# A change to a kernel

A Trainium2 kernel in Tile for eight cores. Each change is traced through the code before it is run; then its result is given, and at the end why.

## The inputs

From the reference program:

~~~python
D_MODEL = 2048
BATCH = 1
SEQ = 256
DEPTH = 1
SSM_EXPAND = 2
D_INNER = SSM_EXPAND * D_MODEL
SSM_HEAD_DIM = 64
SSM_HEADS = D_INNER // SSM_HEAD_DIM
SSM_GROUPS = 8
SSM_HEADS_PER_GROUP = SSM_HEADS // SSM_GROUPS
SSM_STATE = 128
SSM_CONV = 4
SSM_CHUNK = 256
D_XBC = D_INNER + 2 * SSM_GROUPS * SSM_STATE
ATTN_HEAD_DIM = 128
ATTN_HEADS = D_MODEL // ATTN_HEAD_DIM
D_ATTN = ATTN_HEADS * ATTN_HEAD_DIM
MOBA_BLOCK = 256
MOBA_TOPK = 3
MOBA_QCHUNK = 32
REL_BUCKETS = 32
REL_MAX_DIST = 128
D_FF = 5632
FFN_CONV = 3
EPS = 1e-6
IN_SPLITS = (D_INNER, D_XBC, SSM_HEADS, D_ATTN, D_ATTN, D_ATTN, 2 * D_MODEL)
D_IN_PROJ = sum(IN_SPLITS)
kernel_name = "hybrid_ssd_moba_convffn"
_drawn_inputs = setup_float32
def setup_float32(seed: int = 0) -> dict:
    key = jax.random.key(0)
    ks = jax.random.split(key, 24)
    f32 = jnp.float32
    def nrm(k, shape, scale):
        return jax.random.normal(k, shape, f32) * scale
    dt0 = jnp.exp(jax.random.uniform(ks[5], (DEPTH, SSM_HEADS), f32, math.log(1e-3), math.log(1e-1)))
    return {
        "x": nrm(ks[0], (BATCH, SEQ, D_MODEL), 1.0),
        "attn_norm_w": 1.0 + nrm(ks[1], (DEPTH, D_MODEL), 0.02),
        "w_in": nrm(ks[2], (DEPTH, D_MODEL, D_IN_PROJ), D_MODEL ** -0.5),
        "b_gate": nrm(ks[3], (DEPTH, 2 * D_MODEL), 0.02),
        "ssm_conv_w": nrm(ks[4], (DEPTH, SSM_CONV, D_XBC), SSM_CONV ** -0.5),
        "ssm_conv_b": nrm(ks[6], (DEPTH, D_XBC), 0.02),
        "ssm_dt_bias": dt0 + jnp.log(-jnp.expm1(-dt0)),
        "ssm_a_log": jnp.log(jax.random.uniform(ks[7], (DEPTH, SSM_HEADS), f32, 1.0, 16.0)),
        "ssm_d": 1.0 + nrm(ks[8], (DEPTH, SSM_HEADS), 0.1),
        "ssm_norm_w": 1.0 + nrm(ks[9], (DEPTH, D_INNER), 0.02),
        "q_norm_w": 1.0 + nrm(ks[10], (DEPTH, ATTN_HEAD_DIM), 0.02),
        "k_norm_w": 1.0 + nrm(ks[11], (DEPTH, ATTN_HEAD_DIM), 0.02),
        "rel_bias": nrm(ks[12], (REL_BUCKETS, ATTN_HEADS), 0.5),
        "w_ssm_out": nrm(ks[13], (DEPTH, D_INNER, D_MODEL), D_INNER ** -0.5),
        "w_attn_out": nrm(ks[14], (DEPTH, D_ATTN, D_MODEL), D_ATTN ** -0.5),
        "w_out": nrm(ks[15], (DEPTH, D_MODEL, D_MODEL), D_MODEL ** -0.5),
        "ffn_norm_w": 1.0 + nrm(ks[16], (DEPTH, D_MODEL), 0.02),
        "w_up": nrm(ks[17], (DEPTH, D_MODEL, 2 * D_FF), D_MODEL ** -0.5),
        "ffn_conv_w": nrm(ks[18], (DEPTH, FFN_CONV, 2 * D_FF), FFN_CONV ** -0.5),
        "ffn_conv_b": nrm(ks[19], (DEPTH, 2 * D_FF), 0.02),
        "w_down": nrm(ks[20], (DEPTH, D_FF, D_MODEL), D_FF ** -0.5),
    }
def setup_float32(seed=0):
    import zlib
    import numpy as np
    out = dict(_drawn_inputs(seed))
    spreads = {}
    factors = {'attn_norm_w': 3.18,
     'b_gate': 8.0,
     'ssm_conv_b': 3.889,
     'ssm_norm_w': 5.463,
     'q_norm_w': 8.0,
     'k_norm_w': 8.0,
     'ffn_norm_w': 4.356,
     'ffn_conv_b': 4.303,
     'ssm_d': 42.442}
    for name, (base, spread) in spreads.items():
        noise = np.random.default_rng([zlib.crc32(name.encode()), seed]).standard_normal(out[name].shape)
        drawn = base * np.exp(spread * noise) if base else spread * noise
        out[name] = __import__('jax').numpy.asarray(drawn.astype(out[name].dtype))
    for name, factor in factors.items():
        out[name] = (out[name] * factor).astype(out[name].dtype)
    return out
def setup_inputs():
    return {k: jnp.asarray(v).astype(jnp.bfloat16) for k, v in setup_float32(0).items()}
~~~

## The kernel

This version passes the check below. Parts that the changes do not touch are left out, as marked.

~~~python
import math
import ml_dtypes
import numpy as np
import concourse.bass as bass
from concourse import mybir
AX = ("core_a", "core_b", "hbm")
F32 = mybir.dt.float32
BF = mybir.dt.bfloat16
ACT = mybir.ActivationFunctionType
ALU = mybir.AluOpType
D = 2048
S = 256
KT = 16
NEG = -1e30
EPS = 1e-6
OFF_Z, OFF_X = 0, 4096
OFF_B, OFF_C = 8192, 9216
# ... lines 18 to 41 left out
def _consts():
# ... lines 43 to 48 left out
    sel = np.zeros((128, 8, 128), np.float32)
# ... lines 50 to 52 left out
    oh = np.zeros((128, 384), np.float32)
# ... lines 54 to 66 left out
def kernel(tc, ins, outs):
    nc = tc.nc
    V, A, P, T, SY = nc.vector, nc.scalar, nc.gpsimd, nc.tensor, nc.sync
# ... lines 70 to 72 left out
    d_big = nc.inline_tensor(c_big, name="c_big")
    d_f = nc.inline_tensor(c_f, name="c_f")
    ps_ = SY.partition_id()
    pp_ = P.partition_id()
    def cols(w, off, n, stride):
        return w[0][:, bass.ds(ps_ * stride + off, n)].rearrange("(k p) n -> p k n", p=128)
    from contextlib import ExitStack
    with ExitStack() as root:
        root.enter_context(tc.manual_schedule(engines={mybir.EngineType.PE, mybir.EngineType.Activation, mybir.EngineType.DVE, mybir.EngineType.Pool}))
        const = root.enter_context(tc.tile_pool(name="const", bufs=1))
        wts = root.enter_context(tc.tile_pool(name="wts", bufs=1))
        exch = root.enter_context(tc.tile_pool(name="exch", bufs=1))
        keep = root.enter_context(tc.tile_pool(name="keep", bufs=1))
        dram = root.enter_context(tc.tile_pool(name="dram", bufs=1, space=bass.MemoryType.DRAM))
        pmm = root.enter_context(tc.tile_pool(name="pmm", bufs=4, space=bass.MemoryType.PSUM))
        paux = root.enter_context(tc.tile_pool(name="paux", bufs=4, space=bass.MemoryType.PSUM))
        def mm_ps(name):
            return pmm.tile([128, 512], F32, tag="mm", name=name)
        def aux_ps(name, dt=F32):
            return paux.tile([128, 512 if dt == F32 else 1024], dt, tag="aux", name=name)
        ph1 = ExitStack()
        p1 = ph1.enter_context(tc.tile_pool(name="p1", bufs=1))
        p0 = ph1.enter_context(tc.tile_pool(name="p0", bufs=1))
        chain = []
        def after(inst, dep, why):
            tc.add_manual_dep(inst.ins, dep.ins.name, mybir.DependencyInfo(mybir.DependencyClass.Sync, mybir.DependencyReason.DATA), reason=why)
        def wdma(dst, src, depth=3):
            d = SY.dma_start(out=dst, in_=src)
            if len(chain) >= depth:
                after(d, chain[-depth], "bounded weight prefetch depth")
            chain.append(d)
            return d
        cbf = const.tile([128, 384], BF, name="cbf")
        A.dma_start(out=cbf[:], in_=d_bf[:, :])
        ident, ones, maskneg = cbf[:, 0:128], cbf[:, 128:256], cbf[:, 256:384]
        x = p0.tile([128, 2, D], BF, name="x", offset=0)
        xin = ins["x"][0].rearrange("(t p) n -> p t n", p=128)
        v1 = const.tile([16, 128], BF, name="v1")
        A.dma_start(out=v1[:], in_=ins["attn_norm_w"][0].rearrange("(k p) -> k p", p=128))
# ... lines 112 to 132 stand in the diff
        w_dt = const.tile([128, KT, 8], BF, name="w_dt")
        w_xs = wt(0, [128, KT, 512], "w_xs")
        w_b = wt(16384, [128, KT, 128], "w_b")
        w_c = wt(20480, [128, KT, 128], "w_c")
        w_z = wt(24576, [128, KT, 512], "w_z")
        w_q = wt(40960, [128, KT, 256], "w_q")
        w_k = wt(49152, [128, KT, 256], "w_k")
        w_v = wt(57344, [128, KT, 256], "w_v")
# ... lines 141 to 165 stand in the diff
        ssq = p1.tile([128, 2, 2], F32, name="ssq")
        rx = p1.tile([128, 2], F32, name="rx")
        junk = p0.tile([128, 2, 1024], BF, name="junk", offset=8192)
# ... lines 169 to 187 stand in the diff
        A.activation(junk[:, 0, :], x[:, 0, 1024:2048], ACT.Square, accum_out=ssq[:, 0, 1:2])
        A.activation(junk[:, 0, :], x[:, 1, 1024:2048], ACT.Square, accum_out=ssq[:, 1, 1:2])
# ... lines 190 to 227 stand in the diff
            V.tensor_scalar(rxl[:, t, :], ones_f, rx[:, t:t + 1], None, ALU.mult)
        e1s = exch.tile([128, 8, 4, S], BF, name="e1s", offset=0)
        e1a = exch.tile([128, 8, 2, S], BF, name="e1a", offset=16384)
        ctx1 = tc.collective(replica_groups=GROUPS, shared_outs=[e1s[:], e1a[:]], sems=2)
        cc = ctx1.__enter__()
        xsT = p1.tile([128, 4, S], BF, name="xsT")
        bcT = p1.tile([128, 2, S], BF, name="bcT")
        vav = const.tile([128, 40], F32, name="vav")
        cvw = lambda k, j: vav[:, 8 * k + j:8 * k + j + 1]
        cvb = lambda j: vav[:, 32 + j:33 + j]
        def proj(w, ps):
            for k in range(KT):
                T.matmul(ps, lhsT=w(k), rhs=hT[:, k, :], start=(k == 0), stop=(k == KT - 1))
        def conv_a(ps):
            u0 = p1.tile([128, S], F32, tag="u0", name="u0", bufs=4)
# ... lines 243 to 249 stand in the diff
            for sh in (1, 2, 3):
                V.scalar_tensor_tensor(acc[:, sh:S], u0[:, 0:S - sh], cvw(3 - sh, j), acc[:, sh:S], ALU.mult, ALU.add)
        pxs = [mm_ps(f"ps_xs{j}") for j in range(4)]
        for q in range(4):
# ... lines 254 to 281 stand in the diff
        dtA = p1.tile([128, 2, 8], F32, name="dtA")
        aneg = p1.tile([128, 8], F32, name="aneg")
        for t in range(2):
            V.scalar_tensor_tensor(dtr[:, t, :], pdt[:, 8 * t:8 * t + 8], rx[:, t:t + 1], dtb[:, 0, :], ALU.mult, ALU.add)
        V.scalar_tensor_tensor(dte[:], dtr[:], -1.0, dtr[:], ALU.mult, ALU.min)
# ... lines 287 to 330 stand in the diff
            for t in range(2):
                T.transpose(psp[:, 128 * t:128 * t + 128], spl[:, t, :], ident)
            V.tensor_copy(splT[:], psp[:, 0:S])
        def small_x(t):
            pxx = aux_ps(f"ps_X{t}", BF)
            for j in range(4):
                T.transpose(pxx[:, j * 128:(j + 1) * 128], xsT[:, j, t * 128:(t + 1) * 128], ident)
            for j in range(4):
                dst = xpad[:, t, j, :].rearrange("p (q e) -> p q e", q=4)[:, 0::3, :]
                src = pxx[:, j * 128:(j + 1) * 128].rearrange("p (q e) -> p q e", q=2)
                V.tensor_tensor(dst, src, dt[:, t, 2 * j:2 * j + 2].unsqueeze(2).to_broadcast([128, 2, 64]), ALU.mult)
        cbt = p1.tile([128, 384], BF, name="cbt")
        def small_cb():
            pcb = aux_ps("ps_cb")
            T.matmul(pcb[:, 0:256], lhsT=bcT[:, 0, 0:128], rhs=bcT[:, 1, :], start=True, stop=True)
            T.matmul(pcb[:, 256:384], lhsT=bcT[:, 0, 128:256], rhs=bcT[:, 1, 128:256], start=True, stop=True)
            V.tensor_copy(cbt[:], pcb[:, 0:384])
# ... lines 348 to 355 left out
        def small_tz():
            for h in range(2):
                V.tensor_copy(tabb[:, h, :], tab[:, h:h + 1].to_broadcast([128, 128]))
            for h in range(2):
                ptz = aux_ps(f"ps_tz{h}")
                T.matmul(ptz[:, 0:384], lhsT=tabb[:, h, :], rhs=oh, start=True, stop=True)
                V.tensor_copy(tz[:, h, :], ptz[:, 0:384])
            for h in range(2):
                P.dma_start(out=tzd[h].rearrange("(p n) -> p n", p=128), in_=tz[:, h, :])
            for h in range(2):
                P.dma_start(out=bt[:, h, :], in_=tzd[h, 127:127 + 128 * 383].rearrange("(p r) -> p r", r=383)[:, 0:256])
        def small_vc():
            pvc = aux_ps("ps_vc", BF)
            T.transpose(pvc[:, 0:4], vc[0:4, :], ident[0:4, 0:4])
            V.tensor_copy(nrw[:, 0:4], pvc[:, 0:4])
            V.tensor_copy(dcf[:], dcol[:])
            V.tensor_scalar(wbc[:, 0, :], qkb[:, 0, :], 128.0 ** -0.5, None, ALU.mult)
            V.tensor_copy(wbc[:, 1, :], qkb[:, 1, :])
        ex = p0.tile([128, 8, 384], BF, name="ex", offset=0)
        mx = p0.tile([128, 8, 384], BF, name="mx", offset=10240)
        def decay(h):
            pa = aux_ps(f"ps_al{h}")
            T.matmul(pa[:, 0:256], lhsT=sel[:, h * 128:(h + 1) * 128], rhs=splT[:], start=True, stop=False)
            T.matmul(pa[:, 0:128], lhsT=ident, rhs=maskneg, start=False, stop=True)
            T.matmul(pa[:, 256:384], lhsT=sel[:, h * 128:(h + 1) * 128], rhs=splT[:, 128:256], start=True, stop=False)
# ... lines 381 to 387 stand in the diff
        V.tensor_tensor(rx2[:], rx[:], rx[:], ALU.mult)
        V.tensor_scalar(rx2[:], rx2[:], 1.0 / 128, None, ALU.mult)
        qn = [p1.tile([128, 4, 128], F32, name=f"qn{t}") for t in range(2)]
        qhl = [p1.tile([128, 2, 4, 128], BF, name=f"qhl{t}") for t in range(2)]
        qkT = p1.tile([128, 2, 4, S], BF, name="qkT")
        vtok = p1.tile([128, 2, 256], BF, name="vtok")
        pqk = [None, None]
        def tokproj(t, w, ps):
            for k in range(KT):
                T.matmul(ps, lhsT=hT[:, k, t * 128:(t + 1) * 128], rhs=w[:, k, :], start=(k == 0), stop=(k == KT - 1))
        def qk_sq(t, h):
            A.activation(sqj[:], pqk[t][:, h * 128:(h + 1) * 128], ACT.Square, accum_out=qs[:, t, h:h + 1])
        def qk_norm(t):
            V.tensor_scalar(qs[:, t, :], qs[:, t, :], rx2[:, t:t + 1], EPS, ALU.mult, ALU.add)
            rsqrt(qs[:, t, :], qs[:, t, :], 4)
            V.tensor_scalar(qs[:, t, :], qs[:, t, :], rx[:, t:t + 1], None, ALU.mult)
            for h in range(4):
                V.scalar_tensor_tensor(qn[t][:, h, :], pqk[t][:, h * 128:(h + 1) * 128], qs[:, t, h:h + 1], wbc[:, h // 2, :], ALU.mult, ALU.mult)
            A.activation(qhl[t][:, 0], qn[t][:], ACT.Copy)
            V.tensor_tensor(qhl[t][:, 1], qn[t][:], qhl[t][:, 0], ALU.subtract)
# ... lines 408 to 417 left out
        def ssm_y(j):
            py = aux_ps(f"ps_y{j}")
            for q in range(2):
                h = 2 * j + q
                T.matmul(py[:, 0:256], lhsT=xpad[:, 0, j, q * 128:(q + 1) * 128], rhs=mx[:, h, 0:256], start=(q == 0), stop=False)
                T.matmul(py[:, 128:256], lhsT=xpad[:, 1, j, q * 128:(q + 1) * 128], rhs=mx[:, h, 256:384], start=False, stop=(q == 1))
            V.scalar_tensor_tensor(yz[:, j, :], xsT[:, j, :], dcf[:, j:j + 1], py[:, 0:256], ALU.mult, ALU.add)
            V.tensor_tensor(yz[:, j, :], yz[:, j, :], sz[:, j, :], ALU.mult)
            A.activation(ysq[:, j, :], yz[:, j, :], ACT.Square)
        sz = p1.tile([128, 4, S], BF, name="sz")
        pz = [mm_ps(f"ps_z{j}") for j in range(4)]
        def z_quarter(q):
            for j in range(4):
# ... lines 431 to 468 stand in the diff
                T.matmul(pyn[:, t:t + 1], lhsT=ysq[:, j, t * 128:(t + 1) * 128], rhs=ones[:, 0:1], start=(j == 0), stop=(j == 3))
# ... lines 470 to 491 stand in the diff
        for t in range(2):
            A.activation(vtok[:, t, :], pv[:, 256 * t:256 * t + 256], ACT.Copy, scale=rx[:, t:t + 1])
        gate = keep.tile([128, 2, 2, S], BF, name="gate")
        hbg = const.tile([128, 4], F32, name="hbg")
        fnc = const.tile([128, 2], F32, name="fnc")
        fnw = lambda j: fnc[:, j:j + 1]
        def small_vg():
            pvg = aux_ps("ps_vg", BF)
            T.transpose(pvg[:, 0:6], vg[:], ident[0:6, 0:6])
            V.tensor_scalar(hbg[:], pvg[:, 0:4], 0.5, None, ALU.mult)
            V.tensor_copy(fnc[:], pvg[:, 4:6])
        def gate_mm(b, m):
            ps = mm_ps(f"ps_g{b}{m}")
# ... lines 505 to 507 left out
            gr = p1.tile([128, S], F32, tag="u0", name="gr", bufs=4)
# ... lines 509 to 581 left out
        fcw = lambda k, j: vbv[:, 16 * k + j:16 * k + j + 1]
# ... lines 583 to 591 left out
        w_d0 = wt(63744, [128, 6, 6, 256], "w_d0")
        w_u0 = wt(82176, [128, 5, 1408], "w_u0")
        w_d1 = wt(0, [128, 2, 6, 256], "w_d1")
        kpn = lambda w: w[0].rearrange("(k p) n -> p k n", p=128)
        for q in range(4):
            wdma(w_so[:, 8 * q:8 * q + 8, :], kpn(ins["w_ssm_out"])[:, 8 * q:8 * q + 8, :])
        for q in range(2):
            wdma(w_ao[:, 8 * q:8 * q + 8, :], kpn(ins["w_attn_out"])[:, 8 * q:8 * q + 8, :])
        for q in range(2):
            wdma(w_o[:, 8 * q:8 * q + 8, :], kpn(ins["w_out"])[:, 8 * q:8 * q + 8, :])
        w_up = ins["w_up"]
        for (dst, k0, kn) in ((w_u0, 0, 3), (w_u0, 3, 2), (w_u1, 5, 3), (w_u1, 8, 3), (w_u1, 11, 3), (w_u1, 14, 2)):
            kb = 0 if dst is w_u0 else 5
            d = dst[:, k0 - kb:k0 - kb + kn, :]
            src = lambda off, n: w_up[0][:, bass.ds(ps_ * 704 + off, n)].rearrange("(k p) n -> p k n", p=128)[:, k0:k0 + kn, :]
            wdma(d[:, :, 0:704], src(0, 704))
# ... lines 608 to 617 stand in the diff
        e3 = [p2.tile([128, 8, 2, HV], BF, name=f"e3{i}") for i in range(2)]
        e3s = p2.tile([128, 8, 4], BF, name="e3s")
        ctx2 = tc.collective(replica_groups=GROUPS, shared_outs=[e2[0][:], e2[1][:], e3[0][:], e3[1][:], e3s[:]], sems=5)
        cc = ctx2.__enter__()
        ypay = [p2.tile([128, 2, HV], BF, name=f"ypay{i}") for i in range(2)]
        hpay = [p2.tile([128, 2, HV], BF, name=f"hpay{i}") for i in range(2)]
        spay = p2.tile([128, 4], BF, name="spay")
        x1 = keep.tile([128, 2, S], F32, name="x1")
        HB = "R p m f -> S p R m f"
        for hf in range(2):
            ts_ = slice(hf * HV, hf * HV + HV)
            pop = [mm_ps(f"ps_op{hf}{m}") for m in range(2)]
# ... lines 630 to 633 left out
            for m in range(2):
                for k in range(16):
                    T.matmul(pop[m][:, 128:256], lhsT=w_ao[:, k, m * 128:(m + 1) * 128], rhs=e1a[:, k // 2, k % 2, ts_], start=(k == 0), stop=(k == 15))
                t1 = p2.tile([128, HV], F32, tag="t1", name="t1", bufs=2)
                t2 = p2.tile([128, HV], F32, tag="t2", name="t2", bufs=2)
                V.tensor_tensor(t1[:], pop[m][:, 0:128], gate[:, 0, m, ts_], ALU.mult)
                V.tensor_tensor(t2[:], pop[m][:, 128:256], gate[:, 1, m, ts_], ALU.mult)
                V.tensor_tensor(ypay[hf][:, m, :], t1[:], t2[:], ALU.add)
            inc = cc.remote_dma_broadcast_einops(e2[hf][:], ypay[hf][:], remote_sem=cc.sems[hf], repeat=HB)
            cc.wait_inc(cc.sems[hf], inc, acquire=[e2[hf][:]])
        sqx = p2.tile([128, 2, S], BF, name="sqx")
        for hf in range(2):
            ts_ = slice(hf * HV, hf * HV + HV)
            for m in range(2):
                ps = mm_ps(f"ps_wo{hf}{m}")
# ... lines 649 to 658 stand in the diff
        for i in range(2):
            P.memset(apay[i][0][64:128, 0, :], 0.0)
        pb = p2.tile([128, 11, S + 2], F32, name="pb")
        P.memset(pb[:, :, 0:2], 0.0)
        rb = p2.tile([128, S], F32, name="rb")
# ... lines 664 to 666 left out
        def up_mm(hf, i):
            j = JO[i]
            ps = mm_ps(f"ps_u{hf}_{j}") if i % 2 == 0 else aux_ps(f"ps_u{hf}_{j}")
            for k in range(KT):
                lw = w_u0[:, k, j * 128:(j + 1) * 128] if k < 5 else w_u1[:, k - 5, j * 128:(j + 1) * 128]
                T.matmul(ps[:, 0:HV], lhsT=lw, rhs=e3[hf][:, k // 2, k % 2, :], start=(k == 0), stop=(k == KT - 1))
            return ps
        def up_post(hf, i, ps):
            j = JO[i]
            o = 2 + hf * HV
# ... lines 677 to 688 stand in the diff
                sg[j] = g
            elif j > 5:
                pc, sl = PIECE[j - 6]
                P.tensor_tensor(apay[hf][pc][:, sl, :], sg[j - 6][:], ua[:], ALU.mult)
                if j in (7, 10):
                    send_act(hf, pc)
            else:
                g = p2.tile([128, HV], F32, tag="sg", name="sg", bufs=4)
                A.activation(g[0:64, :], ua[0:64, :], ACT.Silu)
                up = p2.tile([128, HV], F32, tag="up5", name="up5", bufs=2)
                A.activation(up[0:64, :], ua[64:128, :], ACT.Copy)
                V.tensor_tensor(apay[hf][0][0:64, 0, :], g[0:64, :], up[0:64, :], ALU.mult)
        pend = []
        pend2 = []
        def drain(n_keep):
# ... lines 704 to 710 stand in the diff
            if i == 0:
                pq = aux_ps("ps_sx")
                for hf in range(2):
                    for m in range(2):
                        T.matmul(pq[:, hf:hf + 1], lhsT=sqx[:, m, hf * HV:hf * HV + HV], rhs=ones[:, 0:1], start=(m == 0), stop=(m == 1))
                V.tensor_copy(spay[:, 0:2], pq[:, 0:2])
                V.tensor_tensor(spay[:, 2:4], pq[:, 0:2], spay[:, 0:2], ALU.subtract)
# ... lines 718 to 722 left out
        ssx = p2.tile([128, 2], F32, name="ssx")
# ... lines 724 to 727 left out
        for t in range(2):
            V.tensor_scalar(rbl[:, t, :], ones_f, ssx[:, t:t + 1], None, ALU.mult)
        prb = aux_ps("ps_rb")
        for t in range(2):
            T.matmul(prb[:, t * 128:(t + 1) * 128], lhsT=rbl[:, t, :], rhs=ident_f, start=True, stop=True)
        A.activation(rb[:], prb[:, 0:S], ACT.Copy)
        def send_act(hf, pc):
            inc = cc.remote_dma_broadcast_einops(e4[hf][pc][:], apay[hf][pc][:], remote_sem=cc.sems[2 * hf + pc], repeat=HB)
            cc.wait_inc(cc.sems[2 * hf + pc], inc, acquire=[e4[hf][pc][:]])
        for i in range(6, 11):
            pend.append((0, i, up_mm(0, i)))
            drain(4)
        for i in range(11):
# ... lines 741 to 747 stand in the diff
            for m in range(2):
                T.matmul(po[:, m * 128:(m + 1) * 128], lhsT=x1[:, m, ts_], rhs=ident_f, start=(m == 0), stop=False)
            for pc in range(2):
                for r in range(8):
                    wd = w_d0[:, r] if r < 6 else w_d1[:, r - 6]
                    for j in range(6):
                        if PIECE[j][0] == pc:
                            n = 128 if j < 5 else 64
                            T.matmul(po[:, 0:256], lhsT=e4[hf][pc][0:n, r, PIECE[j][1], :], rhs=wd[0:n, j, :], start=False, stop=(pc == 1 and r == 7 and j == 4))
            ob = p2.tile([128, 256], BF, tag="ob", name="ob", bufs=2)
            A.activation(ob[:], po[:, 0:256], ACT.Copy)
            inc = cc.remote_dma_broadcast_einops(e5[hf][:], ob[:], remote_sem=cc.sems[4 + hf], repeat="R p f -> S p R f")
            cc.wait_inc(cc.sems[4 + hf], inc, acquire=[e5[hf][:]])
            SY.dma_start(out=out[0, ts_, :], in_=e5[hf][:].rearrange("p r f -> p (r f)"))
        ctx3.__exit__(None, None, None)
~~~

## The check

Each version is built for the chip and then run in the instruction-level simulator with its race detector on. The run must end, and the outputs must be finite and agree with the reference within bounds. A version can fail by a data race, a semaphore race, a deadlock, NaN or inf, wrong values, a read of memory that it has not written, or a refusal by the build. The simulator fills memory that was never written with NaN and refuses most reads of bytes that still belong to an earlier tile. Tile gives a tile its slot at its first write; tiles of one tag take their slots in the order in which the code first writes them, while other ready work may be reordered; a deadlock over slots is found when the kernel is built. The race detector takes semaphore waits and drains, with what follows from them, as order. Queue order serves between TensorE's matmuls and transposes, except in the row-tile case below; on another engine it does not order a compute instruction's write after an earlier compute instruction's read, whatever the distance. It also counts as data races, when nothing orders them, two engines on one PSUM bank and 32-partition quadrant, reads included; two matmuls from different row tiles of one tiling mode into one bank and quadrant; and two Pool instructions in which different Q7 cores both read or both write the same 16 partitions, the cores being counted from each operand's start partition. A wait on an engine's compute instruction covers its earlier compute instructions. Most reads of SBUF or PSUM bytes last written under another tensor's name are refused, padding included.

## Change 1, to the kernel above

~~~diff
--- before.py
+++ after.py
@@ -112,21 +112,61 @@
         for hf in range(2):
             for t in range(2):
                 SY.dma_start(out=x[:, t, hf * 1024:(hf + 1) * 1024], in_=xin[:, t, hf * 1024:(hf + 1) * 1024])
+        cf = const.tile([128, 384], F32, name="cf")
+        A.dma_start(out=cf[:], in_=d_f[:, :])
+        ident_f, triu_f, ones_f = cf[:, 0:128], cf[:, 128:256], cf[:, 256:384]
         va = const.tile([6, 5, 128], BF, name="va")
+        dtb = const.tile([128, 2, 8], BF, name="dtb")
         cw = ins["ssm_conv_w"][0]
         cb_ = ins["ssm_conv_b"][0]
-        P.dma_start(out=va[0:4, 0:4, :], in_=cw[:, bass.ds(pp_ * 512, 512)].rearrange("k (j p) -> j k p", p=128))
-        P.dma_start(out=va[4:5, 0:4, :], in_=cw[:, bass.ds(pp_ * 128 + 4096, 128)].rearrange("k (j p) -> j k p", p=128))
-        P.dma_start(out=va[5:6, 0:4, :], in_=cw[:, bass.ds(pp_ * 128 + 5120, 128)].rearrange("k (j p) -> j k p", p=128))
-        P.dma_start(out=va[0:4, 4, :], in_=cb_[bass.ds(pp_ * 512, 512)].rearrange("(j p) -> j p", p=128))
-        P.dma_start(out=va[4:5, 4, :], in_=cb_[bass.ds(pp_ * 128 + 4096, 128)].rearrange("(j p) -> j p", p=128))
-        P.dma_start(out=va[5:6, 4, :], in_=cb_[bass.ds(pp_ * 128 + 5120, 128)].rearrange("(j p) -> j p", p=128))
-        cf = const.tile([128, 384], F32, name="cf")
-        P.dma_start(out=cf[:], in_=d_f[:, :])
-        ident_f, triu_f, ones_f = cf[:, 0:128], cf[:, 128:256], cf[:, 256:384]
-        dtb = const.tile([128, 2, 8], BF, name="dtb")
-        P.dma_start(out=dtb[:, 0, :], in_=ins["ssm_dt_bias"][0].partition_broadcast(128))
-        P.dma_start(out=dtb[:, 1, :], in_=ins["ssm_a_log"][0].partition_broadcast(128))
+        vc = const.tile([8, 128], BF, name="vc")
+        qkb = const.tile([128, 2, 128], BF, name="qkb")
+        tab = const.tile([128, 2], BF, name="tab")
+        cbig = const.tile([128, 1408], BF, name="cbig")
+        dcol = const.tile([128, 4], BF, name="dcol")
+        sel, oh = cbig[:, 0:1024], cbig[:, 1024:1408]
+        vg = const.tile([6, 128], BF, name="vg")
+        xsl = p1.tile([128, 2, 256], BF, name="xsl")
+        vb = const.tile([11, 4, 128], BF, name="vb")
+        bg = ins["b_gate"][0]
+        fw = ins["ffn_conv_w"][0]
+        fb = ins["ffn_conv_b"][0]
+        P.memset(tab[:], 0.0)
+        P.memset(tab[32:64, :], NEG)
+        dsk = ins["ssm_d"][0].rearrange("(j q) -> q j", q=2)
+        smalls_ = [
+            (va[0:4, 0:4, :], cw[:, bass.ds(ps_ * 512, 512)].rearrange("k (j p) -> j k p", p=128)),
+            (va[4:5, 0:4, :], cw[:, bass.ds(ps_ * 128 + 4096, 128)].rearrange("k (j p) -> j k p", p=128)),
+            (va[5:6, 0:4, :], cw[:, bass.ds(ps_ * 128 + 5120, 128)].rearrange("k (j p) -> j k p", p=128)),
+            (va[0:4, 4, :], cb_[bass.ds(ps_ * 512, 512)].rearrange("(j p) -> j p", p=128)),
+            (va[4:5, 4, :], cb_[bass.ds(ps_ * 128 + 4096, 128)].rearrange("(j p) -> j p", p=128)),
+            (va[5:6, 4, :], cb_[bass.ds(ps_ * 128 + 5120, 128)].rearrange("(j p) -> j p", p=128)),
+            (dtb[:, 0, :], ins["ssm_dt_bias"][0].partition_broadcast(128)),
+            (dtb[:, 1, :], ins["ssm_a_log"][0].partition_broadcast(128)),
+            (cbig[:], d_big[:, :]),
+            (tab[0:32, :], ins["rel_bias"][:, :]),
+            (dcol[0:64, :], dsk[0].partition_broadcast(64)),
+            (dcol[64:128, :], dsk[1].partition_broadcast(64)),
+            (vc[0:4, :], ins["ssm_norm_w"][0].rearrange("(j p) -> j p", p=128)),
+            (qkb[:, 0, :], ins["q_norm_w"][0].partition_broadcast(128)),
+            (qkb[:, 1, :], ins["k_norm_w"][0].partition_broadcast(128)),
+            (vg[0:2, :], bg[bass.ds(ps_ * 256, 256)].rearrange("(j p) -> j p", p=128)),
+            (vg[2:4, :], bg[bass.ds(ps_ * 256 + 2048, 256)].rearrange("(j p) -> j p", p=128)),
+            (vg[4:6, :], ins["ffn_norm_w"][0].rearrange("(j p) -> j p", p=128)),
+            (xsl[:], ins["x"][0][:, bass.ds(ps_ * 256, 256)].rearrange("(t p) n -> p t n", p=128)),
+        ]
+        for gi, (base, row) in enumerate(((0, 0), (5632, 6))):
+            smalls_ += [
+                (vb[row:row + 5, 0:3, :], fw[:, bass.ds(ps_ * 704 + base, 640)].rearrange("k (j p) -> j k p", p=128)),
+                (vb[row:row + 5, 3, :], fb[bass.ds(ps_ * 704 + base, 640)].rearrange("(j p) -> j p", p=128)),
+                (vb[5:6, 0:3, 64 * gi:64 * gi + 64], fw[:, bass.ds(ps_ * 704 + base + 640, 64)].rearrange("k (j p) -> j k p", p=64)),
+                (vb[5:6, 3, 64 * gi:64 * gi + 64], fb[bass.ds(ps_ * 704 + base + 640, 64)].rearrange("(j p) -> j p", p=64)),
+            ]
+        def sdma(n):
+            with nc.allow_non_contiguous_dma(reason="few tiny vectors"):
+                for _ in range(min(n, len(smalls_))):
+                    d, sr = smalls_.pop(0)
+                    SY.dma_start(out=d, in_=sr)
         w_in = ins["w_in"]
         def wt(off, shape, name, dt=BF):
             return wts.tile(shape, dt, name=name, offset=off)
@@ -141,25 +181,30 @@
         w_g = wt(65536, [128, 2, KT, 256], "w_g")
         for q in range(4):
             wdma(w_xs[:, 4 * q:4 * q + 4, :], cols(w_in, OFF_X, 512, 512)[:, 4 * q:4 * q + 4, :])
+            sdma(2)
         wdma(w_dt[:], cols(w_in, OFF_DT, 8, 8))
-        wdma(w_b[:], cols(w_in, OFF_B, 128, 128))
-        wdma(w_c[:], cols(w_in, OFF_C, 128, 128))
         for q in range(4):
             wdma(w_z[:, 4 * q:4 * q + 4, :], cols(w_in, OFF_Z, 512, 512)[:, 4 * q:4 * q + 4, :])
+            sdma(1)
+        wdma(w_b[:], cols(w_in, OFF_B, 128, 128))
+        sdma(2)
+        wdma(w_c[:], cols(w_in, OFF_C, 128, 128))
         for w_, off in ((w_q, OFF_Q), (w_k, OFF_K), (w_v, OFF_V)):
             for q in range(2):
                 wdma(w_[:, 8 * q:8 * q + 8, :], cols(w_in, off, 256, 256)[:, 8 * q:8 * q + 8, :])
+                sdma(2)
         for b in range(2):
             for q in range(2):
                 wdma(w_g[:, b, 8 * q:8 * q + 8, :], cols(w_in, OFF_G + 2048 * b, 256, 256)[:, 8 * q:8 * q + 8, :])
+                sdma(2)
         xpad = p1.tile([128, 2, 4, 256], BF, name="xpad")
-        V.memset(xpad[:], 0.0)
+        P.memset(xpad[:], 0.0)
         onec = const.tile([128, 1], F32, name="onec")
         V.memset(onec[:], 1.0)
         mhalf = const.tile([128, 1], F32, name="mhalf")
         V.memset(mhalf[:], -0.5)
         spl = p1.tile([128, 2, 128], BF, name="spl")
-        V.memset(spl[:], 0.0)
+        P.memset(spl[:], 0.0)
         def rsqrt(dst, src, n):
             P.tensor_tensor(dst, src, mhalf[:].to_broadcast([128, n]), ALU.pow)
         anw = const.tile([128, 16], F32, name="anw")
@@ -169,19 +214,19 @@
         hT = p1.tile([128, KT, S], BF, name="hT")
         A.activation(junk[:, 0, :], x[:, 0, 0:1024], ACT.Square, accum_out=ssq[:, 0, 0:1])
         V.scalar_tensor_tensor(junk[:, 1, :], x[:, 1, 0:1024], 1.0, x[:, 1, 0:1024], ALU.mult, ALU.mult, accum_out=ssq[:, 1, 0:1])
-        for g in range(4):
-            pt = mm_ps(f"ps_xT{g}").bitcast(BF) if False else aux_ps(f"ps_xT{g}", BF)
-            pt = pt.rearrange("p (k n) -> p k n", k=4)
+        for g in range(8):
+            pt = pmm.tile([128, 1024], BF, tag="mm", name=f"ps_xT{g}") if g % 2 == 0 else aux_ps(f"ps_xT{g}", BF)
+            pt = pt[:, 0:512].rearrange("p (k n) -> p k n", k=2)
             for t in range(2):
-                for j in range(4):
-                    T.transpose(pt[:, j, t * 128:(t + 1) * 128], x[:, t, (4 * g + j) * 128:(4 * g + j + 1) * 128], ident)
+                for j in range(2):
+                    T.transpose(pt[:, j, t * 128:(t + 1) * 128], x[:, t, (2 * g + j) * 128:(2 * g + j + 1) * 128], ident)
             if g == 0:
-                ps1 = pmm.tile([128, 1024], BF, tag="mm", name="ps_v1")
+                ps1 = aux_ps("ps_v1", BF)
                 T.transpose(ps1[:, 0:16], v1[:], ident[0:16, 0:16])
                 V.tensor_copy(anw[:], ps1[:, 0:16])
-            for j in range(4):
-                k = 4 * g + j
-                if j in (1, 3) and not (g == 3 and j == 3):
+            for j in range(2):
+                k = 2 * g + j
+                if g % 2 == 1 and g != 7:
                     A.activation(hT[:, k, :], pt[:, j, :], ACT.Copy, scale=anw[:, k:k + 1])
                 else:
                     V.tensor_scalar(hT[:, k, :], pt[:, j, :], anw[:, k:k + 1], None, ALU.mult)
@@ -190,38 +235,6 @@
         V.tensor_tensor(rx[:].unsqueeze(2), ssq[:, :, 0:1], ssq[:, :, 1:2], ALU.add)
         V.tensor_scalar(rx[:], rx[:], 1.0 / D, EPS, ALU.mult, ALU.add)
         rsqrt(rx[:], rx[:], 2)
-        vc = const.tile([8, 128], BF, name="vc")
-        qkb = const.tile([128, 2, 128], BF, name="qkb")
-        tab = const.tile([128, 2], BF, name="tab")
-        V.memset(tab[:], 0.0)
-        V.memset(tab[32:64, :], NEG)
-        cbig = const.tile([128, 1408], BF, name="cbig")
-        dcol = const.tile([128, 4], BF, name="dcol")
-        with nc.allow_non_contiguous_dma(reason="few tiny vectors"):
-            P.dma_start(out=tab[0:32, :], in_=ins["rel_bias"][:, :])
-            P.dma_start(out=cbig[:], in_=d_big[:, :])
-            dsk = ins["ssm_d"][0].rearrange("(j q) -> q j", q=2)
-            for q in range(2):
-                P.dma_start(out=dcol[64 * q:64 * q + 64, :], in_=dsk[q].partition_broadcast(64))
-        sel, oh = cbig[:, 0:1024], cbig[:, 1024:1408]
-        P.dma_start(out=qkb[:, 0, :], in_=ins["q_norm_w"][0].partition_broadcast(128))
-        P.dma_start(out=qkb[:, 1, :], in_=ins["k_norm_w"][0].partition_broadcast(128))
-        P.dma_start(out=vc[0:4, :], in_=ins["ssm_norm_w"][0].rearrange("(j p) -> j p", p=128))
-        bg = ins["b_gate"][0]
-        vg = const.tile([6, 128], BF, name="vg")
-        P.dma_start(out=vg[0:2, :], in_=bg[bass.ds(pp_ * 256, 256)].rearrange("(j p) -> j p", p=128))
-        P.dma_start(out=vg[2:4, :], in_=bg[bass.ds(pp_ * 256 + 2048, 256)].rearrange("(j p) -> j p", p=128))
-        P.dma_start(out=vg[4:6, :], in_=ins["ffn_norm_w"][0].rearrange("(j p) -> j p", p=128))
-        xsl = p1.tile([128, 2, 256], BF, name="xsl")
-        P.dma_start(out=xsl[:], in_=ins["x"][0][:, bass.ds(pp_ * 256, 256)].rearrange("(t p) n -> p t n", p=128))
-        vb = const.tile([11, 4, 128], BF, name="vb")
-        fw = ins["ffn_conv_w"][0]
-        fb = ins["ffn_conv_b"][0]
-        for gi, (base, row) in enumerate(((0, 0), (5632, 6))):
-            P.dma_start(out=vb[row:row + 5, 0:3, :], in_=fw[:, bass.ds(pp_ * 704 + base, 640)].rearrange("k (j p) -> j k p", p=128))
-            P.dma_start(out=vb[row:row + 5, 3, :], in_=fb[bass.ds(pp_ * 704 + base, 640)].rearrange("(j p) -> j p", p=128))
-            P.dma_start(out=vb[5:6, 0:3, 64 * gi:64 * gi + 64], in_=fw[:, bass.ds(pp_ * 704 + base + 640, 64)].rearrange("k (j p) -> j k p", p=64))
-            P.dma_start(out=vb[5:6, 3, 64 * gi:64 * gi + 64], in_=fb[bass.ds(pp_ * 704 + base + 640, 64)].rearrange("(j p) -> j p", p=64))
         rbx = p1.tile([128, S], F32, name="rbx")
         rxl = p1.tile([128, 2, 128], F32, name="rxl")
         for t in range(2):
@@ -243,7 +256,7 @@
             V.tensor_tensor(u0[:], ps, rbx[:], ALU.mult)
             return u0
         def conv_b(j, u0):
-            acc = p1.tile([128, S], F32, tag="acc", name="acc", bufs=3)
+            acc = p1.tile([128, S], F32, tag="acc", name="acc", bufs=4)
             A.activation(acc[:], u0[:], ACT.Identity, bias=cvb(j), scale=cvw(3, j))
             return acc
         def conv_c(j, u0, acc):
@@ -254,28 +267,28 @@
             for j in range(4):
                 for k in range(4 * q, 4 * q + 4):
                     T.matmul(pxs[j][:, 0:S], lhsT=w_xs[:, k, j * 128:(j + 1) * 128], rhs=hT[:, k, :], start=(k == 0), stop=(k == KT - 1))
-            if q == 2:
-                prx = aux_ps("ps_rx")
-                for t in range(2):
-                    T.matmul(prx[:, t * 128:(t + 1) * 128], lhsT=rxl[:, t, :], rhs=ident_f, start=True, stop=True)
-                V.tensor_copy(rbx[:], prx[:, 0:S])
-                pva = aux_ps("ps_va", BF)
-                for k in range(5):
-                    T.transpose(pva[:, 8 * k:8 * k + 6], va[:, k, :], ident[0:6, 0:6])
-                V.tensor_copy(vav[:].rearrange("p (k j) -> p k j", k=5)[:, :, 0:6], pva[:, 0:40].rearrange("p (k j) -> p k j", k=5)[:, :, 0:6])
+        prx = aux_ps("ps_rx")
+        for t in range(2):
+            T.matmul(prx[:, t * 128:(t + 1) * 128], lhsT=rxl[:, t, :], rhs=ident_f, start=True, stop=True)
+        V.tensor_copy(rbx[:], prx[:, 0:S])
+        pva = aux_ps("ps_va", BF)
+        for k in range(5):
+            T.transpose(pva[:, 8 * k:8 * k + 6], va[:, k, :], ident[0:6, 0:6])
+        V.tensor_copy(vav[:].rearrange("p (k j) -> p k j", k=5)[:, :, 0:6], pva[:, 0:40].rearrange("p (k j) -> p k j", k=5)[:, :, 0:6])
         pdt = aux_ps("ps_dt")
         for t in range(2):
             for k in range(KT):
                 T.matmul(pdt[:, 8 * t:8 * t + 8], lhsT=hT[:, k, t * 128:(t + 1) * 128], rhs=w_dt[:, k, :], start=(k == 0), stop=(k == KT - 1))
+        def conv_pair(js, us, accs):
+            for sh in (1, 2, 3):
+                for j, u0, acc in zip(js, us, accs):
+                    V.scalar_tensor_tensor(acc[:, sh:S], u0[:, 0:S - sh], cvw(3 - sh, j), acc[:, sh:S], ALU.mult, ALU.add)
         u = [None] * 6
         ac = [None] * 6
-        u[0] = conv_a(pxs[0][:, 0:S])
-        ac[0] = conv_b(0, u[0])
-        u[1] = conv_a(pxs[1][:, 0:S])
-        ac[1] = conv_b(1, u[1])
-        conv_c(0, u[0], ac[0])
-        u[2] = conv_a(pxs[2][:, 0:S])
-        ac[2] = conv_b(2, u[2])
+        for j in range(4):
+            u[j] = conv_a(pxs[j][:, 0:S])
+            ac[j] = conv_b(j, u[j])
+        conv_pair((0, 1), u[0:2], ac[0:2])
         dtr = p1.tile([128, 2, 8], F32, name="dtr")
         dt = p1.tile([128, 2, 8], F32, name="dt")
         dte = p1.tile([128, 2, 8], F32, name="dte")
@@ -287,44 +300,27 @@
         A.activation(aneg[:], dtb[:, 1, :], ACT.Exp)
         A.activation(dte[:], dte[:], ACT.Exp)
         A.activation(dte[:], dte[:], ACT.Ln, bias=onec[:])
-        conv_c(1, u[1], ac[1])
+        conv_pair((2, 3), u[2:4], ac[2:4])
         V.scalar_tensor_tensor(dt[:], dtr[:], 0.0, dte[:], ALU.max, ALU.add)
         for t in range(2):
             V.scalar_tensor_tensor(dtA[:, t, :], dt[:, t, :], -1.0, aneg[:], ALU.mult, ALU.mult)
-        A.activation(xsT[:, 0, :], ac[0][:], ACT.Silu)
-        u[3] = conv_a(pxs[3][:, 0:S])
-        ac[3] = conv_b(3, u[3])
-        A.activation(xsT[:, 1, :], ac[1][:], ACT.Silu)
-        conv_c(2, u[2], ac[2])
-        A.activation(xsT[:, 2, :], ac[2][:], ACT.Silu)
-        conv_c(3, u[3], ac[3])
-        A.activation(xsT[:, 3, :], ac[3][:], ACT.Silu)
-        pb_ = mm_ps("ps_b")
-        proj(lambda k: w_b[:, k, :], pb_[:, 0:S])
-        u[4] = conv_a(pb_[:, 0:S])
-        ac[4] = conv_b(4, u[4])
-        pac = aux_ps("ps_acs")
-        T.matmul(pac[:, 0:8], lhsT=triu_f, rhs=dtA[:, 0, :], start=True, stop=True)
-        T.matmul(pac[:, 8:16], lhsT=ones_f, rhs=dtA[:, 0, :], start=True, stop=False)
-        T.matmul(pac[:, 8:16], lhsT=triu_f, rhs=dtA[:, 1, :], start=False, stop=True)
-        conv_c(4, u[4], ac[4])
-        A.activation(bcT[:, 0, :], ac[4][:], ACT.Silu)
-        pc_ = mm_ps("ps_c")
-        proj(lambda k: w_c[:, k, :], pc_[:, 0:S])
+        for j in range(4):
+            A.activation(xsT[:, j, :], ac[j][:], ACT.Silu)
         acs = p1.tile([128, 2, 8], F32, name="acs")
         nacs = p1.tile([128, 2, 8], F32, name="nacs")
-        V.tensor_copy(acs[:], pac[:, 0:16].rearrange("p (t h) -> p t h", t=2))
-        V.tensor_scalar(nacs[:], acs[:], -1.0, None, ALU.mult)
         res = p1.tile([128, 2, 8], F32, name="res")
-        V.tensor_copy(spl[:, :, 0:8], acs[:])
-        V.tensor_tensor(res[:], acs[:], spl[:, :, 0:8], ALU.subtract)
-        V.tensor_copy(spl[:, :, 8:16], res[:])
-        V.tensor_tensor(res[:], res[:], spl[:, :, 8:16], ALU.subtract)
-        V.tensor_copy(spl[:, :, 16:24], res[:])
-        u[5] = conv_a(pc_[:, 0:S])
-        ac[5] = conv_b(5, u[5])
-        conv_c(5, u[5], ac[5])
-        A.activation(bcT[:, 1, :], ac[5][:], ACT.Silu)
+        def small_acs():
+            pac = aux_ps("ps_acs")
+            T.matmul(pac[:, 0:8], lhsT=triu_f, rhs=dtA[:, 0, :], start=True, stop=True)
+            T.matmul(pac[:, 8:16], lhsT=ones_f, rhs=dtA[:, 0, :], start=True, stop=False)
+            T.matmul(pac[:, 8:16], lhsT=triu_f, rhs=dtA[:, 1, :], start=False, stop=True)
+            V.tensor_copy(acs[:], pac[:, 0:16].rearrange("p (t h) -> p t h", t=2))
+            V.tensor_copy(spl[:, :, 0:8], acs[:])
+            V.tensor_scalar(nacs[:], acs[:], -1.0, None, ALU.mult)
+            V.tensor_tensor(res[:], acs[:], spl[:, :, 0:8], ALU.subtract)
+            V.tensor_copy(spl[:, :, 8:16], res[:])
+            V.tensor_tensor(res[:], res[:], spl[:, :, 8:16], ALU.subtract)
+            V.tensor_copy(spl[:, :, 16:24], res[:])
         splT = p1.tile([128, S], BF, name="splT")
         def small_spl():
             psp = aux_ps("ps_spl", BF)
@@ -381,7 +377,9 @@
             T.matmul(pa[:, 256:384], lhsT=ident, rhs=maskneg, start=False, stop=True)
             A.activation(ex[:, h, 0:256], pa[:, 0:256], ACT.Exp, bias=nacs[:, 0, h:h + 1])
             A.activation(ex[:, h, 256:384], pa[:, 256:384], ACT.Exp, bias=nacs[:, 1, h:h + 1])
-            V.tensor_tensor(mx[:, h, :], ex[:, h, :], cbt[:], ALU.mult)
+        def decay_m(h):
+            eng = V if h % 2 == 0 else P
+            eng.tensor_tensor(mx[:, h, :], ex[:, h, :], cbt[:], ALU.mult)
         qs = p1.tile([128, 2, 4], F32, name="qs")
         sqj = p1.tile([128, 128], BF, name="sqj")
         rx2 = p1.tile([128, 2], F32, name="rx2")
@@ -431,38 +429,56 @@
                 for k in range(4 * q, 4 * q + 4):
                     T.matmul(pz[j][:, 0:S], lhsT=w_z[:, k, j * 128:(j + 1) * 128], rhs=hT[:, k, :], start=(k == 0), stop=(k == KT - 1))
         z_quarter(0)
+        small_acs()
+        z_quarter(1)
         small_spl()
-        z_quarter(1)
         small_x(0)
         z_quarter(2)
-        small_cb()
         decay(0)
         decay(1)
         small_x(1)
-        small_vc()
         z_quarter(3)
-        for h in range(2, 6):
-            decay(h)
+        decay(2)
+        decay(3)
         zrs = []
         for j in range(4):
             zr = p1.tile([128, S], F32, tag="u0", name="zr", bufs=4)
             V.tensor_tensor(zr[:], pz[j][:, 0:S], rbx[:], ALU.mult)
             zrs.append(zr)
+        pb_ = mm_ps("ps_b")
+        proj(lambda k: w_b[:, k, :], pb_[:, 0:S])
+        for h in range(4, 8):
+            decay(h)
+        for j in range(4):
+            A.activation(sz[:, j, :], zrs[j][:], ACT.Silu)
+        u[4] = conv_a(pb_[:, 0:S])
+        ac[4] = conv_b(4, u[4])
+        small_tz()
+        conv_c(4, u[4], ac[4])
+        A.activation(bcT[:, 0, :], ac[4][:], ACT.Silu)
+        pc_ = mm_ps("ps_c")
+        proj(lambda k: w_c[:, k, :], pc_[:, 0:S])
+        small_vc()
+        u[5] = conv_a(pc_[:, 0:S])
+        ac[5] = conv_b(5, u[5])
+        conv_c(5, u[5], ac[5])
+        A.activation(bcT[:, 1, :], ac[5][:], ACT.Silu)
         pqk[0] = mm_ps("ps_qk0")
         tokproj(0, w_q, pqk[0][:, 0:256])
-        decay(6)
-        decay(7)
-        for j in range(4):
-            A.activation(sz[:, j, :], zrs[j][:], ACT.Silu)
-        ssm_y(0)
-        ssm_y(1)
         tokproj(0, w_k, pqk[0][:, 256:512])
-        ssm_y(2)
-        ssm_y(3)
+        small_cb()
+        for h in range(8):
+            decay_m(h)
         for h in range(4):
             qk_sq(0, h)
         pqk[1] = mm_ps("ps_qk1")
         tokproj(1, w_q, pqk[1][:, 0:256])
+        qk_norm(0)
+        for j in range(4):
+            ssm_y(j)
+        tokproj(1, w_k, pqk[1][:, 256:512])
+        for h in range(4):
+            qk_sq(1, h)
         pyn = aux_ps("ps_yn")
         for t in range(2):
             for j in range(4):
@@ -470,22 +486,17 @@
         ryc = p1.tile([128, 2], F32, name="ryc")
         V.tensor_scalar(ryc[:], pyn[:, 0:2], 1.0 / 512, EPS, ALU.mult, ALU.add)
         rsqrt(ryc[:], ryc[:], 2)
-        small_tz()
-        qk_norm(0)
         ryl = p1.tile([128, 2, 128], F32, name="ryl")
         for t in range(2):
             V.tensor_scalar(ryl[:, t, :], ones_f, ryc[:, t:t + 1], None, ALU.mult)
-        tokproj(1, w_k, pqk[1][:, 256:512])
+        pv = mm_ps("ps_v")
+        tokproj(0, w_v, pv[:, 0:256])
         pry = aux_ps("ps_ry")
         for t in range(2):
             T.matmul(pry[:, t * 128:(t + 1) * 128], lhsT=ryl[:, t, :], rhs=ident_f, start=True, stop=True)
         for j in range(4):
             V.scalar_tensor_tensor(yg[:, j, :], yz[:, j, :], nrmw(j), pry[:, 0:S], ALU.mult, ALU.mult)
         inc_s = cc.remote_dma_broadcast_einops(e1s[:], yg[:], remote_sem=cc.sems[0], repeat="R p m f -> S p R m f")
-        for h in range(4):
-            qk_sq(1, h)
-        pv = mm_ps("ps_v")
-        tokproj(0, w_v, pv[:, 0:256])
         qk_norm(1)
         qk_T(0)
         tokproj(1, w_v, pv[:, 256:512])
@@ -608,10 +619,6 @@
             wdma(d[:, :, 704:768], src(5632 + 640, 64))
             wdma(d[:, :, 768:1408], src(5632, 640))
         wdv = ins["w_down"][0].rearrange("(c r) n -> c r n", c=8)
-        for dst, c0, cn in ((w_d0, 0, 6), (w_d1, 6, 2)):
-            for c in range(cn):
-                wdma(dst[:, c, 0:5, :], wdv[c0 + c, 0:640, :].rearrange("(j p) n -> p j n", p=128))
-            wdma(dst[0:64, :, 5, :], wdv[c0:c0 + cn, 640:704, :].rearrange("c p n -> p c n"))
         p2 = root.enter_context(tc.tile_pool(name="p2", bufs=1, reuse_waits="tile"))
         HV = 128
         e2 = [p2.tile([128, 8, 2, HV], BF, name=f"e2{i}") for i in range(2)]
@@ -649,10 +656,16 @@
                 for k in range(16):
                     T.matmul(ps[:, 0:128], lhsT=w_o[:, k, m * 128:(m + 1) * 128], rhs=e2[hf][:, k // 2, k % 2, :], start=(k == 0), stop=(k == 15))
                 V.tensor_tensor(x1[:, m, ts_], ps[:, 0:128], xres[:, m, ts_], ALU.add)
-                V.tensor_scalar(hpay[hf][:, m, :], x1[:, m, ts_], fnw(m), None, ALU.mult)
+                last_h = V.tensor_scalar(hpay[hf][:, m, :], x1[:, m, ts_], fnw(m), None, ALU.mult)
                 A.activation(sqx[:, m, ts_], x1[:, m, ts_], ACT.Square)
             inc = cc.remote_dma_broadcast_einops(e3[hf][:], hpay[hf][:], remote_sem=cc.sems[2 + hf], repeat=HB)
             cc.wait_inc(cc.sems[2 + hf], inc, acquire=[e3[hf][:]])
+        for dst, c0, cn in ((w_d0, 0, 6), (w_d1, 6, 2)):
+            for c in range(cn):
+                d_ = wdma(dst[:, c, 0:5, :], wdv[c0 + c, 0:640, :].rearrange("(j p) n -> p j n", p=128))
+                if c0 + c == 0:
+                    after(d_, last_h, "keep the fabric free for the x1 exchange")
+            wdma(dst[0:64, :, 5, :], wdv[c0:c0 + cn, 640:704, :].rearrange("c p n -> p c n"))
         e4 = [[exch.tile([128, 8, 3, HV], BF, name=f"e4{i}{p}", offset=12288 * i + 6144 * p) for p in range(2)] for i in range(2)]
         e5 = [p2.tile([128, 8, 256], BF, name=f"e5{i}") for i in range(2)]
         apay = [[p2.tile([128, 3, HV], BF, name=f"apay{i}{p}") for p in range(2)] for i in range(2)]
@@ -677,12 +690,15 @@
             V.tensor_tensor(pb[:, j, o:o + HV], ps[:, 0:HV], rb[:, hf * HV:hf * HV + HV], ALU.mult)
             ua = p2.tile([128, HV], F32, tag="ua", name="ua", bufs=6)
             A.activation(ua[:], pb[:, j, o:o + HV], ACT.Identity, bias=fcb(j), scale=fcw(2, j))
-            return ua
+            ub = p2.tile([128, HV], F32, tag="ub", name="ub", bufs=4)
+            A.activation(ub[:], pb[:, j, o - 1:o - 1 + HV], ACT.Copy, scale=fcw(1, j))
+            return ua, ub
         def up_post2(hf, i, ua):
             j = JO[i]
             o = 2 + hf * HV
-            for sh in (1, 2):
-                V.scalar_tensor_tensor(ua[:], pb[:, j, o - sh:o - sh + HV], fcw(2 - sh, j), ua[:], ALU.mult, ALU.add)
+            ua, ub = ua
+            V.scalar_tensor_tensor(ua[:], pb[:, j, o - 2:o - 2 + HV], fcw(0, j), ua[:], ALU.mult, ALU.add)
+            P.tensor_tensor(ua[:], ua[:], ub[:], ALU.add)
             if j < 5:
                 g = p2.tile([128, HV], F32, tag="sg", name="sg", bufs=4)
                 A.activation(g[:], ua[:], ACT.Silu)
@@ -704,7 +720,7 @@
             while len(pend) > n_keep:
                 hf, i, ps = pend.pop(0)
                 pend2.append((hf, i, up_post(hf, i, ps)))
-                if len(pend2) > 1:
+                if len(pend2) > 2:
                     up_post2(*pend2.pop(0))
         for i in range(6):
             pend.append((0, i, up_mm(0, i)))
@@ -741,7 +757,8 @@
             pend.append((1, i, up_mm(1, i)))
             drain(max(1, 4 - i))
         drain(0)
-        up_post2(*pend2.pop(0))
+        while pend2:
+            up_post2(*pend2.pop(0))
         for hf in range(2):
             ts_ = slice(hf * HV, hf * HV + HV)
             po = mm_ps(f"ps_dn{hf}")
~~~

### Trace

1. Hunks in order.
 - cf moves to the ACT queue. Small loads go into the list `smalls_`, issued on SP by `sdma(n)`, with `ps_` instead of `pp_`. The `tab` memsets move to Pool.
 - `w_b`/`w_c` load after `w_z`, with `sdma` calls interleaved. The `xpad` and `spl` memsets move to Pool.
 - x transposes: eight groups of two k-tiles, alternating tags "mm" and "aux"; `ps_v1` moves to "aux".
 - `acc` bufs 3 to 4. `prx`/`pva` move after the projection. `conv_pair` interleaves convolutions. B/C convolutions and `small_acs` move into the z phase.
 - `decay` splits: `decay_m` writes `mx` on V for even h, on Pool for odd h. The order of small_*, `ssm_y`, `qk_*` and `pv` changes.
 - `w_down` loads move behind `last_h`.
 - The FFN convolution gains tag "ub" (bufs 4) and a Pool add; `pend2` holds two.

2. Are all small loads issued? The list has 19 entries plus 2 × 4 = 27. The calls ask for 4×2 = 8, then 4×1 to reach 12, 2 to reach 14, 3×2×2 to reach 26, and the w_g loop asks for 8 more, of which `min(n, len(smalls_))` allows the last one. All 27 leave. The lambda-free tuples bind `row` and `base` at append time, so loop variables do not leak.

3. Are the loads legal on SP? Every pair is bf16 to bf16, so no cast, which the Trainium skill ties to GpSimd. None accumulates. `dcol` reads 2-byte runs, 64×4 per call, far under 65,535 descriptors per engine. The `with nc.allow_non_contiguous_dma` covers each issue.

4. `P.memset(tab[:], 0.0)` then `P.memset(tab[32:64, :], NEG)`. Partitions 32..47 are written by core 2 in the first and, counting from start partition 32, by core 0 in the second; 48..63 by cores 3 and 1. Here queue order alone does not suffice: the Trainium skill's GPSIMD page says consecutive Pool instructions are no barrier between cores and a wait on the producer's completion is needed. Does anything give that wait? Both writes go to one tile, and Tile's per-instruction hook records RAW, WAR and WAW from the access history, with a semaphore wait emitted when the required tick is ahead of what the engine has observed. The overlapping write gives a WAW edge. Whether that edge becomes a wait on Pool's own queue is not visible in the code. This stays the weakest point.

5. The other memsets moved to Pool, `xpad[:]` and `spl[:]`, start at partition 0 over 128 partitions; later writers are V, ordered by Tile across engines. `tab[0:32]` on SP overlaps only the first memset, a cross-engine edge. SP's wait there is on the head of the Pool queue, so it cannot block the weight chain for long.

6. Transposes: slots. "mm" takes g = 0, 2, 4, 6 into four slots; "aux" first writes are ps_v1, xT1, xT3, xT5, then xT7 on ps_v1's slot, free after `V.tensor_copy(anw[:], ...)`. Shape: `pt[:, 0:512]` gives k=2, n=256; g=7, j=1 writes k=15. All 16 k are covered. V takes even g and 7, ACT takes 1, 3, 5; each group has one reader in its own bank. `anw` is written before the first scale.

7. Projections: pxs reuse the four "mm" slots after hT evacuation, which they need anyway. `vav` and `rbx` are written before `conv_a`. For `conv_pair((0, 1), ...)` the zip yields j=0 and 1, shifts 1, 2, 3 with taps 2, 1, 0, as in `conv_c`. Four "u0" slots hold u[0..3], four "acc" slots hold ac[0..3]; no fifth is written before a release.

8. "u0" onward: zr[0..3] take u[0..3]'s slots after `conv_pair((2, 3), ...)`. u[4] takes zr[0]'s slot, whose reader `A.activation(sz[:, j, :], zrs[j][:], ACT.Silu)` stands earlier. Could a wait close a cycle? V at u[4] waits for ACT's sz 0, behind exp of decay 7, which needs PE's decay 7, needing aux slots freed by earlier exps. None of these needs u[4]. No cycle.

9. "mm" onward: pz after `conv_a` of pxs; `pb_` on pz[0], `pc_` on pz[1], pqk[0], pqk[1] on pz[2], pz[3], all after the four zr reads. `pv` needs `pb_` released by `conv_a`, long before. pqk[1]'s q half is complete before its k half starts and no read of that bank comes between, since `qk_sq(1, h)` follows both.

10. Moved reads. `small_acs` reads dtA, written above; `small_spl` follows it. `small_x` follows the xsT Silus. `decay` reads nacs and splT, both written. `small_cb` follows both bcT Silus. `small_vc` writes dcf and wbc before `ssm_y` and `qk_norm(0)`. `sz` is written before `ssm_y`. All present.

11. `mx` at 10240 overlaps junk (8192 to 12288). Pool's first write is h=1, reading ex from ACT and cbt from V; both producers follow ACT's and V's last junk uses. Operands are bf16 SBUF, legal for Pool. Pool's odd h slices and V's even slices are disjoint. `ssm_y(0)` reads h=0 and 1 from both engines; these are tile dependencies.

12. `w_down`: the loads still precede the po matmuls. `after(d_, last_h, ...)` ties the first to V's hf=1, m=1 write. last_h needs w_o and e2, loaded or sent earlier, nothing behind d_. w_d0 ends at 63744+18432 = 82176, where w_u0 starts. `wdma(dst[0:64, :, 5, :]...)` leaves 64..127 unwritten, and n=64 reads only the lower half.

13. FFN: ub is pb at shift 1 times fcw(1); V adds shift 2 times fcw(0); Pool adds ub. For hf=0, o−1 = 1, zeroed by `P.memset(pb[:, :, 0:2], 0.0)`; for hf=1, o−1 = 129, written in hf 0 for the same j. Values agree with the old loop. Copy with an AP scale is used elsewhere with anw. At most three pairs are pending, under 4 ub and 6 ua slots. The `up_post2` order is unchanged, so sg and apay order stands; `while pend2` empties both leftovers before the down matmuls. Growth is 2 KiB of p2 and 1 KiB of p1; the totals cannot be formed.

14. Weighing: slots, taps, banks and counts close. The riskiest new access is Pool's second memset of `tab`, closed by Tile's WAW tracking over one tile; if no wait is emitted there, a data race would be met first. The forecast is a pass, with that race as the main alternative.

Verdict before the run: it passes the check (chance of passing: 62 in 100).

### Result

The version passed the check.

## Why change 1 passed

A near version deadlocked:

~~~text
concourse.bass_interp.DeadlockException: Deadlock detected!
Tile acc_423 (needed by I-424, InstActivation from kernel.py::260) is waiting for a slot of tag 'acc' (without tag= or offset=, a tile's tag is its name) of pool 'p1' (bufs=3); all of that tag's slots are held by acc_411, acc_415, acc_419.
Tile w_ao_1105 (needed by I-1115, InstDMACopy from kernel.py::100) is waiting for a slot of tag 'offset=16384 bytes=8192 bufs=1 align_bytes=32' of pool 'wts' (bufs=1); live tiles on the bytes of that tag's free slots: w_b_151, w_c_152.
[cut]
~~~

From that version to this one:

~~~diff
--- before.py
+++ after.py
@@ -257,5 +257,5 @@
             return u0
         def conv_b(j, u0):
-            acc = p1.tile([128, S], F32, tag="acc", name="acc", bufs=3)
+            acc = p1.tile([128, S], F32, tag="acc", name="acc", bufs=4)
             A.activation(acc[:], u0[:], ACT.Identity, bias=cvb(j), scale=cvw(3, j))
             return acc
~~~

The place that could most easily have broken is the tag `acc`. The loop `for j in range(4):` now calls `conv_b` four times before any of those accumulators is finished. The last use of `ac[0]` is `A.activation(xsT[:, j, :], ac[j][:], ACT.Silu)` at j = 0, which the code issues on ACT after all four `conv_b` activations. ACT is listed in `tc.manual_schedule`, so its instructions keep that order.

With `bufs=3` the fourth accumulator has no slot. The near version's message shows exactly this: `acc_423`, needed by the activation I-424, waits while `acc_411`, `acc_415` and `acc_419` hold all three slots. I-424 stands on ACT ahead of the Silus that would free them, so the wait closes on itself. The `w_ao_1105` line, held by `w_b_151` and `w_c_152`, is likely a consequence: `w_b` and `w_c` are read further down.

`bufs=4` gives `ac[0]` to `ac[3]` a slot each. `ac[4]` and `ac[5]` come after the four Silus and reuse freed slots. In the kernel before the change three slots sufficed, because the Silu of `ac[0]` preceded `conv_b(3, u[3])`.

The rule is the check's: a tile gets its slot at its first write. Which lines break it comes from the code and the message.

The trace in hindsight. Step 7 decided it: it counts four "acc" slots for `ac[0]` to `ac[3]` and no fifth before a release, which is what the near version lacks. It did not say that the releasing Silus stand behind the fourth activation on ACT. Step 14 ranked the `tab` memsets as riskiest; step 4 left their wait to a guess about Tile. The pass settles that doubt for the detector only, since it would count two Q7 cores writing the same 16 partitions as a race; the chip was not run. Recounted: 27 small loads, w_d0 ending at 82176, 1 KiB of `acc` and 2 KiB of `ub` growth all hold.

To carry over. When a software pipeline is regrouped so that more tiles of one tag are written before the first is finished, count the tiles live at the last first-write, and check whether the instruction that frees the oldest stands behind that write on the same in-order engine.
